# A change to a kernel

A Trainium2 kernel in raw Bass. Each change is traced through the code before it is run; then its result is given, and at the end why.

## The inputs

From the reference program:

~~~python
D_MODEL = 1024
BATCH = 1
SEQ = 256
DEPTH = 1
CTX_LEN = 256
GRID_W = 64
GLA_HEADS = 4
GLA_DK = 128
GLA_DV = 256
GLA_RANK = 16
GLA_TAU = 16.0
GLA_CHUNK = 64
GLA_QK = GLA_HEADS * GLA_DK
GLA_V = GLA_HEADS * GLA_DV
RET_HEADS = 4
RET_DK = 128
RET_DV = 256
RET_CHUNK = 128
RET_QK = RET_HEADS * RET_DK
RET_V = RET_HEADS * RET_DV
ROPE_BASE = 10000.0
N_GROUPS = 4
EXPERTS_PER_GROUP = 8
N_EXPERTS = N_GROUPS * EXPERTS_PER_GROUP
TOP_K = 2
EXPERT_FF = 256
MOE_BLOCK = 128
NORM_EPS = 1e-6
IN_SPLITS = (GLA_QK, GLA_QK, GLA_V, GLA_V, GLA_RANK, GLA_RANK,
             RET_QK, RET_QK, RET_V, RET_V, D_MODEL, D_MODEL)
IN_WIDTH = sum(IN_SPLITS)
HEAD_DIM = 64
ROPE_THETA = 10000.0
EPS = 1e-6
ATTN_SCALE = HEAD_DIM ** -0.5
Q_BLOCK = 128
DSA_HEADS = 8
DSA_Q_RANK = 256
DSA_KV_RANK = 128
IDX_HEADS = 8
IDX_DIM = 64
IDX_SCALE = IDX_HEADS ** -0.5 * IDX_DIM ** -0.5
DSA_TOPK_MAX = 256
NSA_HEADS = 8
NSA_KV_HEADS = 2
NSA_GROUP = NSA_HEADS // NSA_KV_HEADS
CMP_BLOCK = 32
def setup_inputs(seed=0):
    out = dict(first_inputs(seed))
    for name, value in second_inputs(seed + 1).items():
        if name != "x":
            out[name + "_2"] = value
    return out
def setup_inputs(seed=0):
    import zlib
    import numpy as np
    out = dict(_drawn_inputs(seed))
    spreads = {}
    factors = {'b_router_group': 8.0,
     'b_router_expert': 2.759,
     'norm1_g_2': 2.772,
     'dsa_cq_g_2': 3.261,
     'dsa_ckv_g_2': 8.0,
     'idx_k_ln_g_2': 3.867,
     'idx_k_ln_b_2': 4.706,
     'dsa_qn_g_2': 8.0,
     'dsa_kn_g_2': 8.0,
     'nsa_cmp_pe_2': 8.0,
     'nsa_qn_g_2': 8.0,
     'nsa_kn_g_2': 8.0,
     'norm2_g_2': 8.0,
     'mem_norm_g_2': 8.0,
     'xq_norm_g_2': 8.0,
     'xk_norm_g_2': 8.0,
     'norm3_g_2': 9.602}
    for name, (base, spread) in spreads.items():
        noise = np.random.default_rng([zlib.crc32(name.encode()), seed]).standard_normal(out[name].shape)
        drawn = base * np.exp(spread * noise) if base else spread * noise
        out[name] = __import__('jax').numpy.asarray(drawn.astype(out[name].dtype))
    for name, factor in factors.items():
        out[name] = (out[name] * factor).astype(out[name].dtype)
    return out
~~~

## The kernel

This version passes the check below. Parts that the changes do not touch are left out, as marked.

~~~python
import numpy as np
import concourse.bass as bass
from concourse import mybir
from contextlib import ExitStack
F32 = mybir.dt.float32
U32 = mybir.dt.uint32
ALU = mybir.AluOpType
ACT = mybir.ActivationFunctionType
AX = mybir.AxisListType
P = 128
L = 256
NT = L // P
D = 1024
KD = D // P
HEADS, DK, DV = 4, 128, 256
RANK = 16
TAU = 16.0
EPS = 1e-6
# ... lines 19 to 37 left out
TC = TW // KD
# ... lines 39 to 45 left out
    at, where = 0, {}
# ... lines 47 to 54 left out
        at, m = where[name]
# ... lines 56 to 102 left out
    def one(self):
        self.n += 1
        return self.n
# ... lines 106 to 111 left out
    at, where = 0, {}
# ... lines 113 to 118 left out
def plan():
    sums, freed = [], []
    def tile(*names):
        sums.extend(names)
        freed.append(("sum", len(sums)))
# ... lines 124 to 126 left out
    sums.extend(["xkT0", "xkT1"])
    freed.append(("xv", 1))
# ... lines 129 to 153 stand in the diff
    tile("gate0")
    for i in range(8):
        if i < 7:
            sums.append(f"fac{i + 1}")
            tile(f"gate{i + 1}")
# ... lines 159 to 167 stand in the diff
    sums.extend(["g2a", "g2b", "rc"])
    for name in ("mr0", "bg0", "br0", "mg1"):
        pair(name)
    sums.extend(["yt01", "yt00"])
# ... lines 172 to 197 left out
    for p in range(2):
        folded(f"ao{p}")
        freed.extend([(f"ao{p}.3",)] * 2)
    for j in range(2):
        tile(f"xq{j}")
# ... lines 203 to 222 stand in the diff
    colat, ncol = offsets(COLS)
    rowat, nrow = offsets(ROWS)
    st = ExitStack()
    with st:
        def sb(name, shape):
            return st.enter_context(nc.sbuf_tensor(name, shape, F32))
        def sem(name):
            return st.enter_context(nc.semaphore(name))
# ... lines 231 to 250 left out
        hv = sb("hv", [P, 16])
        hr = sb("hr", [P, 16])
        wukv = sb("wukv", [P, 128])
        memkv = sb("memkv", [P, 2048])
# ... lines 255 to 276 left out
        def region(at, *dims):
            n = int(np.prod(dims))
            v = arena[:, at:at + n]
            names = "abcd"[:len(dims)]
            if len(dims) == 1:
                return v
            return v.rearrange("p (%s) -> p %s" % (" ".join(names), " ".join(names)),
                               **{names[k]: dims[k] for k in range(1, len(dims))})
        ident, ones = C("ident"), C("ones")
        hl = hTl[:, :].rearrange("p (k t) -> p k t", k=KD)
        hc = hTc[:, :].rearrange("p (k t) -> p k t", k=KD)
        QK, V, ST, FA, LC, LL, CX, SC, GT = 0, 4096, 8192, 12288, 14336, 16384, 18432, 24576, 25600
# ... lines 289 to 292 left out
        lrT = region(QK + 2048, 512)
        sc32 = region(SC + 512, KD, 32)
        wlr = region(V + 2048, 1024)
# ... lines 296 to 302 stand in the diff
        gv, rv = region(V, NT, HEADS * DV), region(V + 2048, NT, HEADS * DV)
        sg, sr = region(ST, HEADS, 2, DV), region(ST + 2048, HEADS, 2, DV)
        kd_g, kd_r = region(FA, 2, NT, 512), region(LC, 2, NT, 512)
        fac = [region(FA, 2048), region(LC, 2048)]
        gkc, gvc = region(CX, NT, 512), region(CX + 1024, NT, 1024)
        rkc, rvc = region(CX + 3072, NT, 512), region(CX + 4096, NT, 1024)
        folds_l, folds_c = region(ST, 4, 4, P), region(ST + 2048, 4, 4, P)
        parts_l, parts_c = region(SC, 4, 256), region(GT, 4, 256)
# ... lines 311 to 318 left out
        ada2 = region(LL, 4 * TC)
# ... lines 320 to 384 left out
        pair_sum = region(9896, 2, 4)
# ... lines 386 to 391 stand in the diff
        xP = [region(LC + 512 * n, 512) for n in range(XH)]
# ... lines 393 to 395 left out
        ffh = region(LC, 32, L)
        turn_tables = C("decay")[:, 0:1536].rearrange("p (n f i e) -> p n f i e", n=6, f=2, i=NT)
        NSA_Q, DSA_Q, DSA_K, SLC_K, WIN_K, PLAIN = range(6)
        bank = [st.enter_context(nc.psum_tensor(f"bank{k}", [P, 512], F32)) for k in range(8)]
# ... lines 400 to 402 left out
        fsum = region(0, 16, 640)
# ... lines 404 to 410 left out
        rows_in, reload_in, bias_in, nfin_in = sem("rows_in"), sem("reload_in"), sem("bias_in"), sem("nfin_in")
# ... lines 412 to 422 stand in the diff
        head_var, head_root, og_ready = sem("head_var"), sem("head_root"), sem("og_ready")
# ... lines 424 to 441 left out
        raw_ready, raw_act, raw_dve = sem("raw_ready"), sem("raw_act"), sem("raw_dve")
# ... lines 443 to 457 left out
        ff_ready, ffo_done, x_final = sem("ff_ready"), sem("ffo_done"), sem("x_final")
        sig_ready = sem("sig_ready")
        rows_folded, weights_folded, part_ready, part_taken = (
            sem("rows_folded"), sem("weights_folded"), sem("part_ready"), sem("part_taken"))
        act_step, dve_step = sem("act_step"), sem("dve_step")
        TILES = ((0, 128), (128, 384))
        STEPS = 12
        def folded_at(name):
# ... lines 466 to 471 stand in the diff
                at = KV0 + 256 * (kind + 1) + 128 + HD * (p // 2)
# ... lines 473 to 476 left out
        def _(sp):
# ... lines 478 to 523 left out
            with sp.Fori(1, QUADS) as q:
                for h in range(2):
                    for s in range(RING):
# ... lines 527 to 531 left out
                        dst, landed = ((spare[s], spare_loaded[s]), (ring[:, p, :], tile_loaded[p]))[h]
                        sp.dma_start(dst, stream[q * (2 * RING) + (MOE_AT + RING * h + s)]).then_inc(landed, 16)
            sp.wait_ge(over_ready, 1)
            over = sp.value_load(over_i[0:1, 0:1], min_val=0, max_val=1)
            with sp.If(over > 0):
                sp.wait_ge(main.y_ready, 2 * PAIRS)
                with sp.Fori(0, L // CAP - 1) as r:
                    with sp.Fori(0, QUADS) as q:
                        for h in range(2):
                            for s in range(RING):
# ... lines 542 to 546 left out
                                dst, landed = ((spare[s], more_spare[s]), (ring[:, p, :], more_loaded[p]))[h]
                                sp.dma_start(dst, stream[q * (2 * RING) + (MOE_AT + RING * h + s)]).then_inc(landed, 16)
# ... lines 549 to 551 left out
            for b, (i, n) in enumerate(((0, 1), (1, 0), (0, 0), (1, 1))):
                sp.wait_ge(x_final, b + 1)
                sp.dma_start(out[0, P * i:P * i + P, 512 * n:512 * n + 512],
                             hlat[:, i, 512 * n:512 * n + 512]).then_inc(out_done, 16)
# ... lines 556 to 571 stand in the diff
            pool.wait_ge(y_done, 2)
# ... lines 573 to 599 left out
        def _(act):
# ... lines 601 to 604 left out
            def take(name):
                assert NO[name] == taken.n, (name, SUMS[taken.n])
                act.wait_ge(sum_ready, NO[name] + 1)
                return bank[NO[name] % NB]
            def copy(name, dst, func=ACT.Copy, scale=1.0, two=256):
                b = take(name)
                act.activation(dst, b[:, :].rearrange("p (a b) -> p a b", b=two), func, scale=scale).then_inc(sum_taken, 1)
                taken.one()
            def turn_scaled(name, dst, k, gain):
                b = take(name)
                for n in range(2):
                    act.activation(dst[:, 2 * k + n, :], b[:, 256 * n:256 * n + 256], ACT.Copy,
                                   scale=col(gain, 2 * k + n)).then_inc((act_step, sum_taken)[n], 1)
# ... lines 618 to 625 left out
            def row_squares(src, rows, junk=junk):
                for i in rows:
                    act.activation(junk, src[:, i, :], ACT.Square, accum_out=ss[:, i:i + 1]).then_inc(squares, 1)
                    act.wait_ge(squares, sq.one())
            act.wait_ge(cols_in, 16)
            for k in (0, 2):
                act.wait_ge(raw_ready, k + 1)
                for n in range(2):
                    ins = act.activation(mT2[:, 2 * k + n, :], bank[4 + k][:, 256 * n:256 * n + 256], ACT.Copy,
                                         scale=col("mem_norm", 2 * k + n))
# ... lines 636 to 642 stand in the diff
            act.wait_ge(means, 1)
            act.activation(rt[:, 0:2], ms[:, 0:2], ACT.Sqrt).then_inc(roots, 1)
            def copy_rows(name, dst, r):
                b = take(name)
# ... lines 647 to 670 left out
            for k in range(0, KD, 2):
                act.wait_ge(x_ready, k + 1)
                for c, h in ((1, hc), (0, hl)):
                    ins = act.activation(h[:, k, :], bank[(X_AT + k) % NB][:, 256 * (1 - c):256 * (1 - c) + 256], ACT.Identity,
                                         bias=mod1[:, 2 * k + c:2 * k + c + 1],
                                         scale=mod1[:, 16 + 2 * k + c:16 + 2 * k + c + 1])
                ins.then_inc(x_act, 1)
            act.wait_ge(xv_ready, 1)
            for i in range(NT):
                ins = act.activation(vx[:, i, TC:2 * TC], bank[7][:, 256 * i:256 * i + 256], ACT.Copy, scale=rM[:, i:i + 1])
# ... lines 681 to 704 stand in the diff
                for n in range(3):
                    if between and n:
                        between(n)
# ... lines 708 to 718 stand in the diff
            act.wait_ge(sum_taken, taken.n)
            for d in range(2):
                for s in range(2):
# ... lines 722 to 735 stand in the diff
                copy(f"sr{h}", sr[:, h, :, :])
            def decays(h):
                b = take(f"fac{h}")
# ... lines 739 to 743 left out
                act.activation(m[:, 0, :, 0:2], B[:, :, 63:256:128], ACT.Copy, scale=1.0 / TAU).then_inc(act_step, 1)
                step.one()
                act.activation(m[:, 0, 0, 2:3], B[:, 0, 127:128], ACT.Copy, scale=1.0 / TAU).then_inc(act_step, 1)
                step.one()
                act.activation(m[:, 0, 1, 2:3], B[:, 1, 128:129], ACT.Copy, scale=1.0 / TAU).then_inc(act_step, 1)
                act.wait_ge(act_step, step.one())
                act.activation(m[:, 1, :, :], m[:, 0, :, :], ACT.Copy, scale=-1.0).then_inc(act_step, 1)
                act.wait_ge(act_step, step.one())
                for d in range(2):
                    for i in range(2):
                        act.activation(f[:, d, 128 * i:128 * i + 128], B[:, d, 128 * i:128 * i + 128], ACT.Exp,
                                       scale=-1.0 / TAU, bias=m[:, 0, d, i:i + 1]).then_inc(act_step, 1)
                        step.one()
                        act.activation(f[:, d, 256 + 128 * i:384 + 128 * i], B[:, d, 128 * i:128 * i + 128], ACT.Exp,
                                       scale=1.0 / TAU, bias=m[:, 1, d, i:i + 1]).then_inc(act_step, 1)
                        step.one()
                    act.activation(f[:, d, 512:768], B[:, d, :], ACT.Exp, scale=-1.0 / TAU).then_inc(act_step, 1)
# ... lines 761 to 767 left out
                    if d == 0:
                        last.then_inc(act_step, 1)
# ... lines 770 to 778 left out
            for i in range(8):
# ... lines 780 to 783 left out
                if i < 7:
                    if i >= 1:
                        act.wait_ge(values_taken, i)
                    copy(f"gate{i + 1}", gate[(i + 1) % 2], func=ACT.Silu)
                else:
                    preload(ACT.Sqrt)
                    act.wait_ge(head_var, 1)
# ... lines 791 to 797 stand in the diff
                                       ACT.Copy).then_inc((act_step, sum_taken)[g == 3], 1)
                    for _ in range(3):
                        step.one()
                    taken.one()
            hvv = hv[:, :].rearrange("p (h i) -> p h i", h=8)
            def later_rows_scaled(n):
                act.wait_ge(head_var, 2)
                for h in ((0, 1, 2, 3), (4, 5, 6, 7))[n - 1]:
                    act.activation(og[1][:, h, :], og[1][:, h, :], ACT.Copy, scale=hvv[:, h, 1:2]).then_inc(head_root, 1)
            def gates_of(branch, p, between=None):
                s = sig[branch]
                folded(("mg", "mr")[branch] + str(p), [parts_l], [s[:, 0, 0:256]], between)
                act.wait_ge(sum_taken, taken.n)
# ... lines 811 to 816 left out
            for name in ("g1a", "g1b", "mod2"):
                b = take(name)
                if name == "mod2":
                    src = b[:, :].rearrange("p (s n g r) -> p s g n r", s=2, n=2, g=4)[:, :, :, :, 0]
                    dst = mod2[:, :].rearrange("p (s g n) -> p s g n", s=2, g=4)
                    for q in range(2):
                        act.activation(dst[:, q, :, :], src[:, q, :, :], ACT.Copy).then_inc((act_step, sum_taken)[q], 1)
# ... lines 824 to 1147 left out
            raw_turned("ff", 2, hT3, col("norm3", 4))
            raw_turned("ff", 3, hT3, col("norm3", 6))
            half_squares(2)
# ... lines 1151 to 1158 stand in the diff
            t = Count()
            done = Count()
            def tile():
                n = t.n
                pe.wait_ge(tile_loaded[n % RING], 16 * (n // RING + 1))
                t.one()
                return ring[:, n % RING, :].rearrange("p (k n) -> p k n", k=KD)
            def fresh(name):
                n = done.n
                assert NO[name] == n, (name, SUMS[n])
                if n >= NB:
                    pe.wait_ge(sum_taken, n - NB + 1)
                done.one()
                return bank[n % NB]
            def feature_rows(name, w, h):
                b = fresh(name)
                for n in range(2):
                    for k in range(KD):
                        mm = pe.matmul(b[:, 256 * n:256 * n + 256], w[:, k, 128 * n:128 * n + 128], h[:, k, :],
                                       start=(k == 0), stop=(k == KD - 1))
                mm.then_inc(sum_ready, 1)
            def token_rows(name, w, h):
                b = fresh(name)
                for i in range(NT):
                    for k in range(KD):
# ... lines 1184 to 1190 stand in the diff
                    done.one()
                def product(slot, lhs, rhs, start):
                    if start and at + slot >= NB:
                        pe.wait_ge(sum_taken, at + slot - NB + 1)
# ... lines 1195 to 1202 stand in the diff
                product(0, lambda h, f, k: f[:, 3, k, :], w1[:, 4:8, :], True).then_inc(part_ready, 1)
                pe.wait_ge(part_taken, part + 1)
                product(2, lambda h, f, k: h[:, 4 + k, 0:128], w0[:, 4:8, :], False).then_inc(part_ready, 1)
                pe.wait_ge(part_taken, part + 2)
                pe.wait_ge(weights_folded, fold + 1)
                product(0, lambda h, f, k: f[:, 0, k, :], w0[:, 0:4, :], False).then_inc(sum_ready, 1)
                pe.wait_ge(weights_folded, fold + 3)
                product(1, lambda h, f, k: f[:, 1, k, :], w1[:, 4:8, :], True).then_inc(sum_ready, 1)
                pe.wait_ge(part_taken, part + 3)
                product(2, lambda h, f, k: f[:, 2, k, :], w1[:, 0:4, :], True).then_inc(sum_ready, 1)
                pe.wait_ge(weights_folded, fold + 4)
                product(3, lambda h, f, k: h[:, 4 + k, 128:256], w0[:, 4:8, :], True).then_inc(sum_ready, 1)
# ... lines 1215 to 1306 left out
            pe.wait_ge(x_act, 3)
            for k in range(KD):
                pe.wait_ge((x_act, x_dve)[k % 2], k // 2 + 1)
                for j, h in ((0, hc), (1, hl)):
                    mm = pe.matmul(b[32 * j:32 * j + 32, 0:256], w[:, k, 0:32], h[:, k, :],
# ... lines 1312 to 1332 stand in the diff
            pe.wait_ge(consts_in, 16)
            after, before = C("after"), C("before")
            for d in range(2):
                for s in range(2):
# ... lines 1337 to 1339 left out
                    cross = (d == 0 and s == 0) or (d == 1 and s == 1)
                    mm = pe.matmul(b[:, :], tri, la[:, s, d, :], start=True, stop=not cross)
# ... lines 1342 to 1357 stand in the diff
                    b = fresh(f"{name}{h}")
# ... lines 1359 to 1416 left out
            folded("mg0", tile(), tile(), [(hl, folds_h)])
# ... lines 1418 to 1450 left out
            folded("mr0", tile(), tile(), [(hl, folds_h)])
# ... lines 1452 to 1455 left out
            folded("mg1", tile(), tile(), [(hl, folds_h)])
# ... lines 1457 to 1459 left out
            folded("mr1", tile(), tile(), [(hl, folds_h)])
# ... lines 1461 to 1858 left out
            for c in range(4):
# ... lines 1860 to 1862 left out
                        turn_raw(2 + k, bank[4 + 2 * k], bank[5 + 2 * k])
# ... lines 1864 to 1871 stand in the diff
                    mm.then_inc(part_ready, 1)
                return mm
            def ring_of(q):
                n = len(FREED) - 16 + q
# ... lines 1876 to 1882 left out
            def summed_products(q, which):
                w67, w1, w3, w4 = wsum[q % 2]
# ... lines 1885 to 1892 left out
                if 6 in which:
                    product(6, q, fsum[:, q, 384:512], w67[:, 0, :]).then_inc(ffo_done, 1)
# ... lines 1895 to 1914 left out
        def _(dve):
# ... lines 1916 to 1965 left out
            for k in range(1, KD, 2):
# ... lines 1967 to 1971 left out
                ins.then_inc(x_dve, 1)
            dve.tensor_tensor(fcol[:, :], cols_of("norm1"), cols_of("nfin"), ALU.mult).then_inc(fcol_ready, 1)
            def rows_fold(h, f, halves):
                for k, z in halves:
                    W(dve.tensor_tensor(f[:, 0, k:z, :], h[:, k:z, 128:256], h[:, 4 + k:4 + z, 128:256], ALU.add))
                    dve.tensor_tensor(f[:, 2, k:z, :], h[:, k:z, 0:128], h[:, k:z, 128:256], ALU.subtract)
                    W(dve.tensor_tensor(f[:, 1, k:z, :], f[:, 0, k:z, :], h[:, k:z, 0:128], ALU.subtract))
                    ins = dve.tensor_tensor(f[:, 3, k:z, :], h[:, 4 + k:4 + z, 0:128], f[:, 1, k:z, :], ALU.subtract)
                ins.then_inc(rows_folded, 1)
            def weights_fold(name, w0, w1):
                at, part, fold = folded_at(name)
                b11, b21, b12, b22 = w0[:, 0:4, :], w0[:, 4:8, :], w1[:, 0:4, :], w1[:, 4:8, :]
                dve.wait_ge(part_ready, part + 1)
                dve.tensor_tensor(b11, b12, b11, ALU.subtract).then_inc(weights_folded, 1)
                dve.tensor_tensor(b12, b22, b12, ALU.subtract).then_inc(weights_folded, 1)
                dve.wait_ge(part_ready, part + 2)
                dve.wait_ge(weights_folded, fold + 2)
                dve.tensor_tensor(b22, b22, b11, ALU.subtract).then_inc(weights_folded, 1)
                dve.wait_ge(part_ready, part + 3)
                dve.wait_ge(weights_folded, fold + 3)
                dve.tensor_tensor(b21, b22, b21, ALU.subtract).then_inc(weights_folded, 1)
            def ring_tiles(t):
                return [ring[:, (t + n) % RING, :].rearrange("p (k n) -> p k n", k=KD) for n in range(2)]
            def part_banks(at, c):
                return [bank[4 * c + (at + slot) % NB][:, 0:256] for slot in range(4)]
# ... lines 1997 to 2002 stand in the diff
                dve.wait_ge(sum_ready, at + 1)
                dve.wait_ge(part_taken, part + 2)
                for c, p in enumerate(parts):
                    b = part_banks(at, c)
                    S(dve.tensor_tensor(p[:, 1, :], b[0], p[:, 1, :], ALU.subtract))
                    step.one()
                dve.wait_ge(sum_ready, at + 2)
                for c, p in enumerate(parts):
                    b = part_banks(at, c)
                    S(dve.tensor_tensor(p[:, 2, :], b[1], p[:, 0, :], ALU.add))
# ... lines 2013 to 2019 stand in the diff
                    S(dve.tensor_tensor(p[:, 0, :], part_banks(at, c)[2], p[:, 2, :], ALU.add))
# ... lines 2021 to 2034 stand in the diff
            def settle():
                dve.wait_ge(dve_step, step.n)
            def block_of(v, at):
# ... lines 2038 to 2053 stand in the diff
                for s in range(2):
# ... lines 2055 to 2062 stand in the diff
                    dve.tensor_tensor(kd_r[:, d, s, :].rearrange("p (h k) -> p h k", h=HEADS),
                                      rkc[:, s, :].rearrange("p (h k) -> p h k", h=HEADS),
                                      kdec[:, d, s, :].unsqueeze(2).broadcast_to([P, HEADS, DK]),
# ... lines 2066 to 2071 stand in the diff
                q2 = gq[:, h, :].unsqueeze(1).broadcast_to([P, 2, L])
                k2 = gk[:, h, :].unsqueeze(1).broadcast_to([P, 2, L])
# ... lines 2074 to 2076 left out
                for d in range(2):
                    far, near = (128, 0) if d == 0 else (0, 128)
                    dve.tensor_tensor(F[:, d, 768:896], F[:, d, 768:896], gq[:, h, far:far + 128], ALU.mult).then_inc(dve_step, 1)
# ... lines 2080 to 2086 left out
            def ret_factors(i):
# ... lines 2088 to 2094 left out
                dve.tensor_tensor(rqk[:, h, :, :], rqk[:, h, :, :], cs, ALU.mult).then_inc(dve_step, 1)
# ... lines 2096 to 2110 left out
            for i in range(8):
# ... lines 2112 to 2130 left out
                for j in range(NT):
# ... lines 2132 to 2134 left out
                    dve.bn_aggr(mvv[:, i, j, :], stats[:, 6 * j:6 * j + 6]).then_inc(dve_step, 1)
# ... lines 2136 to 2148 left out
                if i == 3:
                    rows_fold(hl, folds_h, ((0, 4),))
# ... lines 2151 to 2162 stand in the diff
            def earlier_rows_scaled(*heads):
                for h in heads:
                    dve.tensor_scalar(og[0][:, h, :], og[0][:, h, :], hvv[:, h, 0:1], None, ALU.mult).then_inc(og_ready, 1)
# ... lines 2166 to 2168 left out
            weights_fold("mg0", *branch_tiles("mg0"))
# ... lines 2170 to 2191 left out
                    folded("mg1", branch_tiles("mg1"), [parts_l], [block_of(sig[0], 0)])
# ... lines 2193 to 2745 left out
            def weight_sums(q):
                n = len(FREED) - 16 + q
                w = ring[:, n % RING, :].rearrange("p (k n) -> p k n", k=2)
                w67, w1, w3, w4 = wsum[q % 2]
                dve.wait_ge(tile_loaded[n % RING], 16 * (n // RING + 1))
                if q >= 2:
                    dve.wait_ge(ffo_done, q - 1)
                dve.tensor_tensor(w3, w[:, 0, 512:1024], w[:, 1, 512:1024], ALU.subtract)
# ... lines 2754 to 2770 stand in the diff
            def contribute(m, i, n, sign, final=False):
# ... lines 2772 to 2800 left out
def column_tile(w, at, width=TC):
    t = np.zeros((P, KD, TC), w.dtype)
    t[:, :, :width] = w[:, at:at + width].reshape(KD, P, width).transpose(1, 0, 2)
    return t.reshape(P, TW)
def row_tile(w, at):
    return w[at:at + 256].reshape(2, P, 1024).transpose(1, 0, 2).reshape(P, TW)
def stream_of(a):
    ada, win = a["w_ada"][0], a["w_in"][0]
    s = [column_tile(a["w_xk_2"][0], 256 * j) for j in range(2)]
# ... lines 2810 to 2821 stand in the diff
        if i < 7:
            s.append(gate_tiles[i + 1])
# ... lines 2824 to 2826 left out
        for w, at in ((win, mga), (win, mga + 1024), (a["w_branch_gla"][0], 0), (a["w_branch_ret"][0], 0)):
# ... lines 2828 to 2833 left out
    at = 0
# ... lines 2835 to 2867 left out
    bias = np.concatenate([ba[2048:3072], ba[5120:6144], a["norm_final"]])
    cvec = np.stack([cl(a["c"][0]), cl(a["c_ctx"])], 2).reshape(P, KD * 2)
    wlr = np.zeros((65, 2048), np.float32)
    for own in range(2):
# ... lines 2872 to 2891 left out
~~~

## The check

Each version is built for the chip and then run in the instruction-level simulator with its race detector on. The run must end, and the outputs must be finite and agree with the reference within bounds. A version can fail by a data race, a semaphore race, a deadlock, NaN or inf, wrong values, a read of memory that it has not written, or a refusal by the build. The simulator fills memory that was never written with NaN and refuses most reads of bytes that still belong to an earlier tile.

## Change 1, to the kernel above

~~~diff
--- before.py
+++ after.py
@@ -129,25 +129,16 @@
     tile("lr")
     def folded(name):
         sums.extend(f"{name}.{n}" for n in range(4))
-    for i, name in enumerate(("gk0", "gq0", "gk1", "gq1")):
-        sums.extend([f"z{i}0", f"z{i}1"])
-        tile(name)
-        if name[1] == "k":
-            freed[-1] = ("gkc.3",)
-    folded("gkc")
-    for p in range(2):
-        folded(f"gv{p}")
-        freed.extend([(f"gv{p}.3",)] * 2)
+    def pair(name):
+        folded(name)
+        freed.extend([(f"{name}.3",)] * 2)
+    tile("gq0")
+    tile("gq1")
+    for name in ("gk", "gv0", "gv1"):
+        pair(name)
     sums.extend(f"e{d}{s}" for d in range(2) for s in range(2))
-    for j in range(2):
-        tile(f"rk{j}")
-        freed[-1] = ("rkc.3",)
-    folded("rkc")
-    for p in range(2):
-        folded(f"rv{p}")
-        freed.extend([(f"rv{p}.3",)] * 2)
-    for j in range(2):
-        tile(f"rq{j}")
+    for name in ("rk", "rv0", "rv1", "rq"):
+        pair(name)
     sums.extend(f"sg{h}" for h in range(HEADS))
     sums.extend(f"sr{h}" for h in range(HEADS))
     sums.append("fac0")
@@ -159,9 +150,6 @@
         if i in AD_AT:
             sums.append(f"ad{AD_AT[i]}")
             freed.extend([("sum", len(sums))] * 4)
-    def pair(name):
-        folded(name)
-        freed.extend([(f"{name}.3",)] * 2)
     pair("mg0")
     sums.extend(["g1a", "g1b", "mod2"])
     sums.extend(f"ot{k}" for k in range(8))
@@ -203,20 +191,24 @@
         sums.append(f"xqT{j}")
     for j in range(2):
         tile(f"xp{j}0", f"xp{j}1")
-    for j in range(16):
+    for j in range(2):
         tile(f"ff{j}")
+    for p in range(1, 8):
+        pair(f"fp{p}")
     freed.extend(("ffo", j + 1) for j in range(16))
     freed = [f if len(f) == 2 else ("sum", sums.index(f[0]) + 1) for f in freed]
     return sums, freed, moe_at, moe_sums
 SUMS, FREED, MOE_AT, MOE_SUMS = plan()
 NO = {name: n for n, name in enumerate(SUMS)}
-FOLDED_ROWS = {"gkc": 1, "gv0": 2, "gv1": 2, "rkc": 2, "rv0": 2, "rv1": 2, "mg0": 3, "mr0": 3, "mg1": 3, "mr1": 3,
+FOLDED_ROWS = {"rq": 2, "gk": 2, "gv0": 2, "gv1": 2, "rk": 2, "rv0": 2, "rv1": 2, "mg0": 3, "mr0": 3, "mg1": 3, "mr1": 3,
                "bg0": 4, "bg1": 4, "br0": 5, "br1": 5, "ao0": 7, "ao1": 7}
+FOLDED_ROWS.update((f"fp{p}", 8) for p in range(1, 8))
 FOLDED = [name[:-2] for name in SUMS if name.endswith(".0")]
 X_AT = NO["xkT1"] + 1
 BRANCH_PAIRS = ("mg0", "mr0", "bg0", "br0", "mg1", "mr1", "bg1", "br1")
 RAW = {"xk": (0, 0, 0), "rt": (4, 2, 2), "pj": (8, 5, 7), "xq": (12, 7, 9), "ff": (16, 11, 13)}
 ADA_AT = len(FREED) + MOE_RING
+FF_AT = len(FREED) - 16 - 16
 AO_AT = len(FREED) - 16 - 16 - 2 - 2 - 4
 def program(nc, stream, cdram, coldram, rowdram, biasdram, x, ctxt, cvec, wlr_d, wr_d, mem, wukv_d, out):
     where, nconst = const_layout()
@@ -296,7 +288,7 @@
         wlr_own = region(V + 3072, 1024)
         ada1 = [hTl[:, :], hTc[:, :], region(V + 2048, TW), region(ST, TW),
                 region(LL, TW), region(LL + TW, TW), region(LL + 2 * TW, TW), region(LL + 3 * TW, TW)]
-        spt = region(FA, 2, 512)
+        spt = region(FA, 2, 2, 512)
         la = region(LC, 4, 2, HEADS * DK)
         gq, gk = region(QK, HEADS, L), region(QK + 1024, HEADS, L)
         rqk = region(QK + 2048, HEADS, 2, L)
@@ -386,6 +378,7 @@
         PCT = region(FA, 16, P)
         oT2 = region(2048, KD, L)
         folds_o, parts_o = region(LC, 4, 4, P), region(LC + 2048, 4, 256)
+        folds_f, parts_f = memkv[:, :].rearrange("p (f k t) -> p f k t", f=4, k=4), region(25088, 4, 256)
         xn3 = region(4608, NT, D)
         hT3 = region(FA, KD, L)
         qx, qxT = region(22528, NT, 512), region(23552, XH, L)
@@ -412,11 +405,12 @@
         sum_ready, sum_taken = sem("sum_ready"), sem("sum_taken")
         ada_ready, rows_ready, adaT_ready, mod_ready = sem("ada_ready"), sem("rows_ready"), sem("adaT_ready"), sem("mod_ready")
         ada_in, xv_ready = [sem("ada_low_in"), sem("ada_high_in")], sem("xv_ready")
-        x_ready, x_act, x_dve, sc_zero = sem("x_ready"), sem("x_act"), sem("x_dve"), sem("sc_zero")
+        x_ready, x_act, x_dve = sem("x_ready"), sem("x_act"), sem("x_dve")
         own_in, r_ready = sem("own_in"), sem("r_ready")
         sc_ready = sem("sc_ready")
         squares, means, roots, normed = sem("squares"), sem("means"), sem("roots"), sem("normed")
-        lr_ones, rows_zero = sem("lr_ones"), sem("rows_zero")
+        cleared = sem("cleared")
+        z_ready, z_read, z_taken = sem("z_ready"), sem("z_read"), sem("z_taken")
         la_ready, ctxk_ready = sem("la_ready"), sem("ctxk_ready")
         factors, scores, scores_taken, values, values_taken = (
             sem("factors"), sem("scores"), sem("scores_taken"), sem("values"), sem("values_taken"))
@@ -466,6 +460,12 @@
             return NO[name + ".0"], 3 * FOLDED.index(name), 4 * FOLDED.index(name)
         def turn_no(m):
             return m + (m >= 6) + (m >= 7)
+        def ff_block(p):
+            return lambda i, n: ffh[:, 4 * p + 2 * n:4 * p + 2 * n + 2, 128 * i:128 * i + 128]
+        def head_block(v):
+            return lambda i, n: v[:, 2 * n:2 * n + 2, 128 * i:128 * i + 128]
+        def halves(b):
+            return b.rearrange("p (n t) -> p n t", n=2)
         def pair_step(s):
             if s < H2:
                 p, kind = divmod(s, 2)
@@ -556,16 +556,16 @@
             sp.wait_ge(out_done, 64)
         @block.gpsimd
         def _(pool):
-            pool.memset(sc32, 0.0).then_inc(sc_zero, 1)
+            pool.memset(sc32, 0.0).then_inc(cleared, 1)
             pool.wait_ge(squares, 2)
             pool.wait_ge(raw_ready, 4)
-            pool.memset(lrT[64:65, :], 1.0).then_inc(lr_ones, 1)
+            pool.memset(lrT[64:65, :], 1.0).then_inc(cleared, 1)
             pool.wait_ge(adaT_ready, 2)
             pool.dma_start(wr[:, :], wr_d).then_inc(small_in, 16)
             pool.dma_start(wukv[:, :], wukv_d).then_inc(small_in, 16)
             pool.dma_start(rows[:, :], rowdram.partition_broadcast(P)).then_inc(rows_in, 16)
             pool.wait_ge(sum_ready, NO["fac3"] + 1)
-            pool.memset(ada2, 0.0).then_inc(rows_zero, 1)
+            pool.memset(ada2, 0.0).then_inc(cleared, 1)
             pool.wait_ge(values, 8)
             pool.dma_start(hlat, x.rearrange("b (i p) d -> p (b i) d", p=P)).then_inc(reload_in, 16)
             pool.dma_start(region(V, 2048), biasdram[0:2048].partition_broadcast(P)).then_inc(bias_in, 16)
@@ -636,7 +636,7 @@
                 ins.then_inc(raw_act, 1)
             act.wait_ge(cv_in, 16)
             act.activation(sc[:, :], cv[:, :], ACT.Silu).then_inc(sc_ready, 1)
-            act.wait_ge(sc_zero, 1)
+            act.wait_ge(cleared, 1)
             act.activation(sc32[:, :, 0:2], cv[:, :].rearrange("p (k c) -> p k c", c=2), ACT.Silu).then_inc(sc_ready, 1)
             preload(ACT.Sqrt)
             row_squares(memx, (0, 1), junk0)
@@ -681,24 +681,6 @@
             b = take("lr")
             act.activation(lrT[0:64, 0:256], b[0:64, 0:256], ACT.Copy).then_inc(sum_taken, 1)
             taken.one()
-            for i in range(4):
-                if i:
-                    act.wait_ge(la_ready, 2 * i)
-                for d in range(2):
-                    b = take(f"z{i}{d}")
-                    act.activation(spt[:, d, :], b[:, :], ACT.Abs).then_inc(act_step, 1)
-                    act.wait_ge(act_step, step.one())
-                    act.activation(la[:, i, d, :], b[:, :], ACT.Relu, scale=-1.0).then_inc(sum_taken, 1)
-                    taken.one()
-                act.activation(spt, spt, ACT.Exp, scale=-1.0).then_inc(act_step, 1)
-                act.wait_ge(act_step, step.one())
-                act.activation(spt, spt, ACT.Ln, bias=1.0).then_inc(act_step, 1)
-                step.one()
-                j = i // 2
-                if i % 2 == 0:
-                    copy(f"gk{j}", gk[:, 2 * j:2 * j + 2, :])
-                else:
-                    copy(f"gq{j}", gq[:, 2 * j:2 * j + 2, :], scale=DK ** -0.5)
             def folded(name, parts, firsts, between=None):
                 at, part, _ = folded_at(name)
                 act.wait_ge(sum_taken, at)
@@ -708,11 +690,27 @@
                     act.wait_ge(part_ready, part + n + 1)
                     for c, (p, first) in enumerate(zip(parts, firsts)):
                         b = bank[4 * c + (at + (2, 0, 2)[n]) % NB][:, 0:256]
+                        if n == 2 and len(first.shape) == 3:
+                            b = halves(b)
                         ins = act.activation((p[:, 0, :], p[:, 1, :], first)[n], b, ACT.Copy)
                     ins.then_inc(part_taken, 1)
                 for _ in range(4):
                     taken.one()
-            folded("gkc", [parts_c], [gkc[:, 0, 0:256]])
+            def softplus(g):
+                if g:
+                    act.wait_ge(la_ready, 4)
+                for n in range(4):
+                    act.wait_ge(z_ready, 4 * g + n + 1)
+                    act.activation(spt[:, n // 2, n % 2, :], bank[4 + n][:, :], ACT.Abs).then_inc(z_read, 1)
+                act.wait_ge(z_read, 4 * g + 4)
+                act.activation(spt, spt, ACT.Exp, scale=-1.0).then_inc(act_step, 1)
+                act.wait_ge(act_step, step.one())
+                act.activation(spt, spt, ACT.Ln, bias=1.0).then_inc(act_step, 1)
+                step.one()
+            for g in range(2):
+                softplus(g)
+                copy(f"gq{g}", gq[:, 2 * g:2 * g + 2, :])
+            folded("gk", [parts_l, parts_c], [head_block(gk)(0, 0), gkc[:, 0, 0:256]])
             for p in range(2):
                 folded(f"gv{p}", [parts_l, parts_c], [v[:, 0, 512 * p:512 * p + 256] for v in (gv, gvc)])
             act.wait_ge(la_ready, 8)
@@ -722,14 +720,11 @@
                     b = take(f"e{d}{s}")
                     act.activation(kd_g[:, d, s, :], b[:, :], ACT.Exp, scale=-1.0 / TAU).then_inc(sum_taken, 1)
                     taken.one()
-            for j in range(2):
-                copy(f"rk{j}", rqk[:, 2 * j:2 * j + 2, 1, :])
-            folded("rkc", [parts_c], [rkc[:, 0, 0:256]])
+            folded("rk", [parts_l, parts_c], [head_block(rqk[:, :, 1, :])(0, 0), rkc[:, 0, 0:256]])
             for p in range(2):
                 folded(f"rv{p}", [parts_l, parts_c], [v[:, 0, 512 * p:512 * p + 256] for v in (rv, rvc)])
+            folded("rq", [parts_l], [head_block(rqk[:, :, 0, :])(0, 0)])
             act.wait_ge(sum_taken, taken.n)
-            for j in range(2):
-                copy(f"rq{j}", rqk[:, 2 * j:2 * j + 2, 0, :])
             for h in range(HEADS):
                 copy(f"sg{h}", sg[:, h, :, :])
             for h in range(HEADS):
@@ -791,7 +786,7 @@
                     act.activation(hr[:, :], hv[:, :], ACT.Sqrt).then_inc(head_root, 1)
                 if i in AD_AT:
                     m = AD_AT[i]
-                    act.wait_ge(rows_zero, 1)
+                    act.wait_ge(cleared, 3)
                     b = take(f"ad{m}")
                     for g in range(4):
                         act.activation(ada2[32 * g:32 * g + 1, TC * m:TC * m + TC], b[32 * g:32 * g + 1, 0:TC],
@@ -1151,8 +1146,15 @@
             half_squares(3)
             act.wait_ge(means, 7)
             act.activation(rt[:, 0:2], ms[:, 0:2], ACT.Sqrt).then_inc(roots, 1)
-            for j in range(16):
+            for j in range(2):
                 copy(f"ff{j}", ffh[:, 2 * j:2 * j + 2, :], func=ACT.Relu)
+            for p in range(1, 8):
+                folded(f"fp{p}", [parts_f], [ff_block(p)(0, 0)])
+                act.wait_ge(sum_taken, NO[f"fp{p}.3"] + 1)
+                f = ffh[:, 4 * p:4 * p + 4, :]
+                act.activation(f, f, ACT.Relu).then_inc(act_step, 1)
+                act.wait_ge(act_step, step.one())
+                act.activation(f, f, ACT.Square).then_inc(ff_ready, 1)
             assert taken.n == len(SUMS)
         @block.tensor
         def _(pe):
@@ -1184,7 +1186,7 @@
                         mm = pe.matmul(b[:, 256 * i:256 * i + 256], h[:, k, 128 * i:128 * i + 128], w[:, k, :],
                                        start=(k == 0), stop=(k == KD - 1))
                 mm.then_inc(sum_ready, 1)
-            def folded(name, w0, w1, acts):
+            def folded(name, w0, w1, acts, features=False):
                 at, part, fold = folded_at(name)
                 assert at == done.n
                 for _ in range(4):
@@ -1195,8 +1197,13 @@
                     for c, source in enumerate(acts):
                         b = bank[4 * c + (at + slot) % NB][:, 0:256]
                         for k in range(4):
-                            mm = pe.matmul(b, lhs(*source, k), rhs[:, k, :], start=(start and k == 0), stop=(k == 3),
-                                           skip_group_check=True)
+                            if features and c == 0:
+                                for n in range(2):
+                                    mm = pe.matmul(b[:, 128 * n:128 * n + 128], rhs[:, k, 128 * n:128 * n + 128], lhs(*source, k),
+                                                   start=(start and k == 0 and n == 0), stop=(k == 3), skip_group_check=True)
+                            else:
+                                mm = pe.matmul(b, lhs(*source, k), rhs[:, k, :], start=(start and k == 0), stop=(k == 3),
+                                               skip_group_check=True)
                     return mm
                 product(2, lambda h, f, k: h[:, k, 0:128], w0[:, 0:4, :], True).then_inc(part_ready, 1)
                 pe.wait_ge(rows_folded, FOLDED_ROWS[name])
@@ -1312,21 +1319,20 @@
                                    start=(k == 0), stop=(k == KD - 1), skip_group_check=True)
             mm.then_inc(sum_ready, 1)
             pe.wait_ge(own_in, 32)
-            pe.wait_ge(lr_ones, 1)
+            pe.wait_ge(cleared, 2)
             pe.wait_ge(sum_taken, NO["lr"] + 1)
-            key_tiles = []
-            for i in range(4):
-                for d in range(2):
-                    b = fresh(f"z{i}{d}")
-                    own = (wlr, wlr_own)[i // 2]
-                    pe.matmul(b[:, :], lrT[0:65, 128 * (i % 2):128 * (i % 2) + 128], own[0:65, 512 * d:512 * d + 512],
-                              start=True, stop=True).then_inc(sum_ready, 1)
-                w = tile()
-                feature_rows(("gk0", "gq0", "gk1", "gq1")[i], w, hl)
-                if i % 2 == 0:
-                    key_tiles.append(w)
             latents, context = (hl, folds_l), (hc, folds_c)
-            folded("gkc", *key_tiles, [context])
+            for g in range(2):
+                for n in range(4):
+                    i, d = divmod(4 * g + n, 2)
+                    own = (wlr, wlr_own)[g]
+                    if g:
+                        pe.wait_ge(z_taken, n + 1)
+                    pe.matmul(bank[4 + n][:, :], lrT[0:65, 128 * (i % 2):128 * (i % 2) + 128],
+                              own[0:65, 512 * d:512 * d + 512], start=True, stop=True).then_inc(z_ready, 1)
+                feature_rows(f"gq{g}", tile(), hl)
+            pe.wait_ge(z_taken, 8)
+            folded("gk", tile(), tile(), [latents, context], features=True)
             for p in range(2):
                 folded(f"gv{p}", tile(), tile(), [latents, context])
             pe.wait_ge(la_ready, 8)
@@ -1342,16 +1348,10 @@
                     if cross:
                         mm = pe.matmul(b[:, :], ones, la[:, other, d, :], start=False, stop=True)
                     mm.then_inc(sum_ready, 1)
-            key_tiles = []
-            for j in range(2):
-                w = tile()
-                feature_rows(f"rk{j}", w, hl)
-                key_tiles.append(w)
-            folded("rkc", *key_tiles, [context])
+            folded("rk", tile(), tile(), [latents, context], features=True)
             for p in range(2):
                 folded(f"rv{p}", tile(), tile(), [latents, context])
-            for j in range(2):
-                feature_rows(f"rq{j}", tile(), hl)
+            folded("rq", tile(), tile(), [latents], features=True)
             for name, kd, v, n in (("sg", kd_g, gvc, 4), ("sr", kd_r, rvc, 8)):
                 pe.wait_ge(ctxk_ready, n)
                 for h in range(HEADS):
@@ -1864,8 +1864,9 @@
                 raw_turned("ff", c)
                 mm = feature_chunk(b, w, hT3, c)
             mm.then_inc(sum_ready, 1)
-            for j in range(1, 16):
-                feature_rows(f"ff{j}", tile(), hT3)
+            feature_rows("ff1", tile(), hT3)
+            for p in range(1, 8):
+                folded(f"fp{p}", tile(), tile(), [(hT3, folds_f)], features=True)
             def product(m, q, lhs, rhs):
                 mm = pe.matmul(prod[m][:, :], lhs, rhs, start=(q == 0), stop=(q == 15))
                 if q == 15 and m != 6:
@@ -1997,6 +1998,8 @@
             def folded(name, tiles, parts, dsts):
                 weights_fold(name, *tiles)
                 blocks_summed(name, parts, dsts)
+            def like(v, d):
+                return halves(v) if len(d.shape) == 3 else v
             def blocks_summed(name, parts, dsts, between=None):
                 at, part, fold = folded_at(name)
                 dve.wait_ge(sum_taken, at)
@@ -2013,7 +2016,8 @@
                     step.one()
                 settle()
                 for c, (p, dst) in enumerate(zip(parts, dsts)):
-                    ins = dve.tensor_tensor(dst(0, 1), part_banks(at, c)[0], p[:, 2, :], ALU.add)
+                    d = dst(0, 1)
+                    ins = dve.tensor_tensor(d, like(part_banks(at, c)[0], d), like(p[:, 2, :], d), ALU.add)
                 ins.then_inc(sum_taken, 1)
                 dve.wait_ge(sum_ready, at + 3)
                 for c, p in enumerate(parts):
@@ -2021,14 +2025,16 @@
                     step.one()
                 settle()
                 for c, (p, dst) in enumerate(zip(parts, dsts)):
-                    ins = dve.tensor_tensor(dst(1, 1), p[:, 1, :], p[:, 0, :], ALU.add)
+                    d = dst(1, 1)
+                    ins = dve.tensor_tensor(d, like(p[:, 1, :], d), like(p[:, 0, :], d), ALU.add)
                 ins.then_inc(sum_taken, 2)
                 if between:
                     dve.wait_ge(sum_taken, at + 3)
                     between()
                 dve.wait_ge(sum_ready, at + 4)
                 for c, (p, dst) in enumerate(zip(parts, dsts)):
-                    ins = dve.tensor_tensor(dst(1, 0), p[:, 0, :], part_banks(at, c)[3], ALU.subtract)
+                    d = dst(1, 0)
+                    ins = dve.tensor_tensor(d, like(p[:, 0, :], d), like(part_banks(at, c)[3], d), ALU.subtract)
                 ins.then_inc(sum_taken, 1)
             def S(ins):
                 return ins.then_inc(dve_step, 1)
@@ -2038,16 +2044,26 @@
                 return lambda i, n: v[:, i, at + 256 * n:at + 256 * n + 256]
             dve.wait_ge(x_act, 4)
             dve.wait_ge(x_dve, 4)
+            rows_fold(hl, folds_l, ((0, 4),))
+            def gates_begun(g):
+                for n in range(4):
+                    i, d = divmod(4 * g + n, 2)
+                    dve.wait_ge(z_read, 4 * g + n + 1)
+                    dve.tensor_scalar(la[:, i, d, :], bank[4 + n][:, :], -1.0, 0.0, ALU.mult, ALU.max).then_inc(z_taken, 1)
+            def gates_added(g):
+                dve.wait_ge(z_taken, 4 * g + 4)
+                dve.wait_ge(act_step, 2 * g + 2)
+                for n in range(4):
+                    i, d = divmod(4 * g + n, 2)
+                    dve.tensor_tensor(la[:, i, d, :], la[:, i, d, :], spt[:, n // 2, d, :], ALU.add).then_inc(la_ready, 1)
+            first = 5
+            gates_begun(0)
             rows_fold(hc, folds_c, ((0, 4),))
-            for n in range(8):
-                i, d = divmod(n, 2)
-                dve.wait_ge(sum_taken, NO[f"z{i}{d}"] + 1)
-                dve.wait_ge(act_step, 4 * i + 4)
-                dve.tensor_tensor(la[:, i, d, :], la[:, i, d, :], spt[:, n % 2, :], ALU.add).then_inc(la_ready, 1)
-                if n == 3:
-                    rows_fold(hl, folds_l, ((0, 4),))
-            first = 5
-            folded("gkc", [ring_tiles(first)[0], ring_tiles(first + 2)[0]], [parts_c], [block_of(gkc, 0)])
+            gates_added(0)
+            gates_begun(1)
+            weights_fold("gk", *ring_tiles(first + 2))
+            gates_added(1)
+            blocks_summed("gk", [parts_l, parts_c], [head_block(gk), block_of(gkc, 0)])
             for p in range(2):
                 folded(f"gv{p}", ring_tiles(first + 4 + 2 * p), [parts_l, parts_c], [block_of(gv, 512 * p), block_of(gvc, 512 * p)])
             for d in range(2):
@@ -2055,8 +2071,8 @@
                     dve.wait_ge(sum_taken, NO[f"e{d}{s}"] + 1)
                     dve.tensor_tensor(kd_g[:, d, s, :], kd_g[:, d, s, :], gkc[:, s, :], ALU.mult).then_inc(ctxk_ready, 1)
             dve.wait_ge(consts_in, 16)
-            folded("rkc", ring_tiles(first + 8), [parts_c], [block_of(rkc, 0)])
-            dve.wait_ge(sum_taken, NO["rkc.3"] + 1)
+            folded("rk", ring_tiles(first + 8), [parts_l, parts_c], [head_block(rqk[:, :, 1, :]), block_of(rkc, 0)])
+            dve.wait_ge(sum_taken, NO["rk.3"] + 1)
             kdec = C("kdec").rearrange("p (d s h) -> p d s h", d=2, s=2)
             for d in range(2):
                 for s in range(2):
@@ -2066,6 +2082,7 @@
                                       ALU.mult).then_inc(ctxk_ready, 1)
             for p in range(2):
                 folded(f"rv{p}", ring_tiles(first + 10 + 2 * p), [parts_l, parts_c], [block_of(rv, 512 * p), block_of(rvc, 512 * p)])
+            folded("rq", ring_tiles(first + 14), [parts_l], [head_block(rqk[:, :, 0, :])])
             def gla_factors(h):
                 dve.wait_ge(sum_taken, NO[f"fac{h}"] + 1)
                 F = fac[h % 2].rearrange("p (d s) -> p d s", d=2)
@@ -2151,12 +2168,11 @@
             dve.wait_ge(values_taken, 8)
             hvv = hv[:, :].rearrange("p (h i) -> p h i", h=8)
             dve.tensor_tensor(hvv[:, 0:4, :], mvv[:, 0:4, :, 0], mvv[:, 0:4, :, 0], ALU.mult).then_inc(dve_step, 1)
+            step.one()
+            dve.tensor_scalar(hvv[:, 4:8, :], mvv[:, 4:8, :, 1], EPS, None, ALU.add).then_inc(dve_step, 1)
             dve.wait_ge(dve_step, step.one())
-            dve.tensor_tensor(hvv[:, 0:4, :], hvv[:, 0:4, :], mvv[:, 0:4, :, 1], ALU.add).then_inc(dve_step, 1)
-            dve.wait_ge(dve_step, step.one())
-            dve.tensor_copy(hvv[:, 4:8, :], mvv[:, 4:8, :, 1]).then_inc(dve_step, 1)
-            dve.wait_ge(dve_step, step.one())
-            dve.tensor_scalar(hv[:, :], hv[:, :], EPS, None, ALU.add).then_inc(head_var, 1)
+            dve.scalar_tensor_tensor(hvv[:, 0:4, :], hvv[:, 0:4, :], EPS * DK, mvv[:, 0:4, :, 1],
+                                     ALU.add, ALU.add).then_inc(head_var, 1)
             dve.wait_ge(head_root, 1)
             dve.reciprocal(hv[:, :], hr[:, :]).then_inc(head_var, 1)
             dve.wait_ge(head_var, 2)
@@ -2754,17 +2770,29 @@
                 dve.tensor_tensor(w4, w[:, 1, 0:512], w[:, 0, 0:512], ALU.subtract)
                 dve.tensor_tensor(w1, w[:, 0, 0:512], w[:, 1, 512:1024], ALU.add)
                 dve.tensor_tensor(w67, w[:, :, 0:512], w[:, :, 512:1024], ALU.add).then_inc(weights_folded, 1)
-            for j in range(16):
+            def squares_summed(p):
+                f = ffh[:, 4 * p:4 * p + 4, :].rearrange("p (j n) t -> p j n t", j=2)
+                s = fsum[:, 2 * p:2 * p + 2, :]
+                dve.wait_ge(ff_ready, p + 2)
+                dve.tensor_tensor(s[:, :, 0:256], f[:, :, 0, :], f[:, :, 1, :], ALU.add)
+                dve.tensor_tensor(s[:, :, 256:384], f[:, :, 0, 0:128], f[:, :, 1, 128:256], ALU.add)
+                dve.tensor_tensor(s[:, :, 384:512], f[:, :, 0, 128:256], f[:, :, 0, 0:128], ALU.subtract)
+                dve.tensor_tensor(s[:, :, 512:640], f[:, :, 1, 0:128], f[:, :, 1, 128:256], ALU.subtract).then_inc(rows_folded, 2)
+            dve.wait_ge(raw_act, RAW["ff"][1] + 4)
+            dve.wait_ge(raw_dve, RAW["ff"][2] + 4)
+            rows_fold(hT3, folds_f, ((0, 4),))
+            for j in range(2):
                 dve.wait_ge(sum_taken, NO[f"ff{j}"] + 1)
                 f = ffh[:, 2 * j:2 * j + 2, :]
                 dve.tensor_tensor(f, f, f, ALU.mult).then_inc(ff_ready, 1)
-                dve.wait_ge(ff_ready, j + 1)
-                dve.tensor_tensor(fsum[:, j, 0:256], f[:, 0, :], f[:, 1, :], ALU.add)
-                dve.tensor_tensor(fsum[:, j, 256:384], f[:, 0, 0:128], f[:, 1, 128:256], ALU.add)
-                dve.tensor_tensor(fsum[:, j, 384:512], f[:, 0, 128:256], f[:, 0, 0:128], ALU.subtract)
-                dve.tensor_tensor(fsum[:, j, 512:640], f[:, 1, 0:128], f[:, 1, 128:256], ALU.subtract).then_inc(rows_folded, 1)
-                if j >= 14:
-                    weight_sums(j - 14)
+            for p in range(1, 8):
+                weights_fold(f"fp{p}", *ring_tiles(FF_AT + 2 * p))
+                squares_summed(p - 1)
+                blocks_summed(f"fp{p}", [parts_f], [ff_block(p)])
+                if p == 7:
+                    weight_sums(0)
+                    weight_sums(1)
+                    squares_summed(7)
             for q in range(2, 16):
                 weight_sums(q)
             last = {}
@@ -2810,12 +2838,8 @@
     s += [column_tile(a["w_xv_2"][0], 256 * j) for j in range(2)]
     s.append(column_tile(win, 3072, 32))
     gqa, gka, gva, gga, rqa, rka, rva, rga, mga = 0, 512, 1024, 2048, 3104, 3616, 4128, 5152, 6176
-    for j in range(2):
-        s += [column_tile(win, gka + 256 * j), column_tile(win, gqa + 256 * j)]
-    s += [column_tile(win, gva + 256 * j) for j in range(4)]
-    s += [column_tile(win, rka + 256 * j) for j in range(2)]
-    s += [column_tile(win, rva + 256 * j) for j in range(4)]
-    s += [column_tile(win, rqa + 256 * j) for j in range(2)]
+    for at, n in ((gqa, 2), (gka, 2), (gva, 4), (rka, 2), (rva, 4), (rqa, 2)):
+        s += [column_tile(win, at + 256 * j) for j in range(n)]
     gate_tiles = [column_tile(win, gga + 256 * i if i < 4 else rga + 256 * (i - 4)) for i in range(8)]
     s.append(gate_tiles[0])
     for i in range(8):
~~~

### Trace

1. The hunks in order.
- `plan`: the z sums go; gk, rk, rq become folded pairs; ff2 to ff15 become fp1 to fp7; `pair` moves up.
- `FOLDED_ROWS` gains rq, gk (2) and fp (8); `FF_AT` is new.
- `spt` doubles to FA..FA+2048; `folds_f` in `memkv` and `parts_f` at 25088..26112 are new.
- Semaphores: `cleared` replaces `sc_zero`, `lr_ones`, `rows_zero`; `z_ready`, `z_read`, `z_taken` are new.
- Helpers `ff_block`, `head_block`, `halves`.
- Pool: three memsets increment `cleared`; the waits are 1 (act), 2 (pe), 3 (act).
- Act: `softplus` on banks 4 to 7; the gq copy loses `DK ** -0.5`; folded gk, rk, rq, fp; Relu and Square on `ffh`.
- Pe: `features` matmuls; z matmuls into banks 4 to 7.
- Dve: `like`, `gates_begun`, `gates_added`, EPS * DK, `squares_summed`, `rows_fold(hT3, ...)`.
- `stream_of`: order gq, gk, gv, rk, rv, rq.

2. Semaphore `cleared`. Can different increments meet `act.wait_ge(cleared, 1)`? The second memset sits behind `pool.wait_ge(squares, 2)`, and `squares` comes from `row_squares(memx, ...)`, which act issues after its wait on `cleared`. So 1 means the first memset. The third memset waits on `sum_ready` for fac3, which pe produces long after `pe.wait_ge(cleared, 2)`. Values 1, 2 and 3 each name one memset.

3. The z banks, first write. For g = 0, pe writes banks 4 to 7 without `fresh`. Act last read bank 7 at `vx ... bank[7]`, before its lr copy on the same queue; pe waits `sum_taken >= NO["lr"] + 1`. Act's x reads also precede that copy. `part_banks` uses `4 * c + (at + slot) % NB`, which fits NB = 4. `bank[(X_AT + k) % NB]` then lies in banks 0 to 3, whatever X_AT is. Pe also waited on `x_dve` up to 4 in the lr loop. The old readers are ordered.

4. The z banks, readers. Act waits `z_ready >= 4g+n+1`, runs Abs and increments `z_read`. Dve waits `z_read >= 4g+n+1` before its `tensor_scalar` on the same bank, so act and dve never share a bank at once; the Trainium skill, "PSUM — Partial Sum Buffer", counts even two readers as a collision. For g = 1, n = 0..3, pe waits `z_taken` 1..4. Before gk's context products in banks 4 to 7, pe waits `z_taken >= 8`. The op has one PSUM input and an fp32 SBUF output: legal. max(-z, 0) equals the old Relu with scale -1.

5. `spt` and `la`. Exp waits `z_read >= 4g+4`; Ln waits `act_step`. The old wait `4 * i + 4` shows `act_step` at 0 on entry, so the new counts are 1, 2 for g = 0 and 3, 4 for g = 1, matching `act_step >= 2g+2`. The second round of Abs waits `la_ready >= 4`, after dve's four reads of `spt`. `spt` now overlaps `kd_g`, which act writes after `act.wait_ge(la_ready, 8)`. Earlier users of FA+1024..FA+2048 are not printed.

6. Deadlock around gk? Dve order: folds_l, begun(0), folds_c, added(0), begun(1), `weights_fold("gk")`, added(1), `blocks_summed`. Act order: softplus(0), copy gq0, softplus(1), copy gq1, folded gk. Pe: z0, gq0, z1, gq1, gk. `weights_fold` waits `part_ready` part+1 to part+3. The third needs `part_taken >= part+1` from act's folded, which follows softplus(1) and copy gq1. Softplus(1) needs `la_ready` 4, given by added(0) earlier. No cycle forms. `rows_folded` reaches 2 after both folds, as "gk": 2 asks. Ring tiles: gq at 5, 6; gk at 7, 8 (`first + 2`); gv 9 to 12; rk 13, 14; rv 15 to 18; rq 19, 20 (`first + 14`). This matches the stream.

7. `folds_l` moved earlier. It occupies ST..ST+2048, which `ada1` uses as `region(ST, TW)`. The write follows `x_act >= 4`, whose activations need `mod1`, the result of the ada products; the old `folds_c` write stood at the same point. That chain orders it.

8. `features` matmuls. The stationary `rhs[:, k, 128n:128n+128]` and moving `lhs` give [feature, token] in columns 128n. `start` is set only at k = 0, n = 0. The PSUM page says that this clears the bits of the whole bank and that a later group on disjoint columns overwrites where bits are clear: the allowed idiom. With start False (second product in slot 2, later slot 0) both halves accumulate. Destination `head_block(v)(i, n)` takes heads 2n, 2n+1 and tokens 128i, shape [128, 2, 128], matching `halves`. The transposed sums are elementwise and keep the algebra.

9. Scale. q is now larger by sqrt(128), so the GLA head output o grows by the same factor. The normaliser becomes mean² + var + EPS * DK, which is DK times the old value. The factor cancels exactly, provided every GLA term is linear in `gq`; the printed factor lines multiply by `gq` once. Lines 761 to 767 and 2074 to 2076 are left out.

10. `hv` waits. The two first ops raise `dve_step` by 2, the wait covers both, and `scalar_tensor_tensor` increments `head_var`. All of `hv` is written before Sqrt.

11. The ff phase. FF_AT is the index of ff0, so fp p uses tiles FF_AT+2p and +1; FREED keeps 16 entries there. `ff_ready`: dve gives 1, 2; act gives p+2 for p = 1..7. Can act's increment overtake dve's? Act's Square for p = 1 follows `sum_taken >= NO["fp1.3"] + 1`, produced by dve after both squares. `squares_summed(0)` waits 2, `squares_summed(7)` waits 9. Act's `first` write into `ffh` precedes Relu on its queue; dve's `blocks_summed` p+1 writes other columns. Is act's own first write ordered before Relu? It increments `part_taken` part+3; pe waits on it before slot 2's last product, whose `sum_ready` leads to dve's `sum_taken`. Ordered.

12. `rows_folded`. With ao at 7, `rows_fold(hT3, ...)` gives 8, and eight increments of 2 end at 24. The old code ended at 7 + 16 = 23. The pe waits that go with `summed_products` are left out and untouched by the diff. If they use base 7 + q + 1, value 8+q must cover `fsum[q]`: for q = 0 value 8 is only the fold. However, pe reaches them after fp7, which follows squares_summed(0..5) through `weights_folded`; q = 14, 15 would wait 22, 23: 22 is met by squares_summed(6), while `fsum[14]` is written by squares_summed(7). Pe's `weights_folded` wait for q ≥ 2 comes from `weight_sums(q)`, which dve issues after squares_summed(7), so later reads trail it. Whether another unprinted increment lies between is not shown.

13. `weights_folded` base for `weight_sums` grows with FOLDED; the pe side is not printed. `parts_f` spans 25088..26112; not all of its earlier users and of those of `memkv` are printed, and the first writes follow `raw_act`, `raw_dve` and `part_ready` of the ff phase, after xp.

14. Weighing. No printed line gives a certain fault. The riskiest new access is pe's read of `fsum` under the shifted `rows_folded` count, closed as far as printed by `weight_sums(q)` following `squares_summed(7)`; second is the reuse of banks 4 to 7, closed by `pe.wait_ge(z_taken, 8)`. The version is expected to pass.

Verdict before the run: it passes the check (chance of passing: 62 in 100).

### Result

The version passed the check. It also gave the right result on a Trainium2 chip.

## Why change 1 passed

A near version failed with a data race:

~~~text
PsumBankConflict: PSUM bank conflict (core 0): Activation READ(bank4) and the earlier DVE READ(bank4) both use PSUM bank 4, partitions 0-31, and nothing orders them: the earlier instruction is DVE instruction #34 and engine Activation is only synchronized with DVE instructions through #28.
Prior Instruction I-8198 : DVE TensorScalarPtr wait:S[z_ready]>=1 out=[dt.float32@arena_set+14336:[[26624, 128], [1, 512]]] in=[dt.float32@bank4_set:[[512, 128], [1, 512]], -1, 0] op0=AluOpType.mult reverse0=False op1=AluOpType.max reverse1=False apply_transpose=False is_tensor_scalar_addr=False is_scalar_tensor_tensor=False is_tensor_tensor_scan=False negate_second_output=False  update:S[z_taken]++1
[cut]
~~~

From that version to this one:

~~~diff
--- before.py
+++ after.py
@@ -1328,10 +1328,8 @@
                     own = (wlr, wlr_own)[g]
                     if g:
-                        pe.wait_ge(z_read, n + 1)
                         pe.wait_ge(z_taken, n + 1)
                     pe.matmul(bank[4 + n][:, :], lrT[0:65, 128 * (i % 2):128 * (i % 2) + 128],
                               own[0:65, 512 * d:512 * d + 512], start=True, stop=True).then_inc(z_ready, 1)
                 feature_rows(f"gq{g}", tile(), hl)
-            pe.wait_ge(z_read, 8)
             pe.wait_ge(z_taken, 8)
             folded("gk", tile(), tile(), [latents, context], features=True)
@@ -2051,5 +2049,5 @@
                 for n in range(4):
                     i, d = divmod(4 * g + n, 2)
-                    dve.wait_ge(z_ready, 4 * g + n + 1)
+                    dve.wait_ge(z_read, 4 * g + n + 1)
                     dve.tensor_scalar(la[:, i, d, :], bank[4 + n][:, :], -1.0, 0.0, ALU.mult, ALU.max).then_inc(z_taken, 1)
             def gates_added(g):
~~~

The change moves the z products into `bank[4 + n]` and gives each bank two readers: act's `ACT.Abs` and dve's `tensor_scalar(la[:, i, d, :], bank[4 + n][:, :], -1.0, 0.0, ALU.mult, ALU.max)`. The deciding rule comes from the Trainium skill, "PSUM — Partial Sum Buffer": two engines on one bank and quadrant at once collide, a read against a read included.

In the near version dve waited on `z_ready`, as act does, so one matmul released both readers and nothing ordered them. The message names that pair: the prior instruction I-8198 is the `TensorScalarPtr` with `wait:S[z_ready]>=1`, reading `bank4_set` with -1, 0, mult and max, against an Activation read of bank4, the Abs for g = 0, n = 0 (the Abs for g = 1 follows `act.wait_ge(la_ready, 4)` and is ordered after that dve read). By the same page such a collision raises an error on trn2 and readers can get wrong data; no chip run of the near version is shown.

The passing version has `dve.wait_ge(z_read, 4 * g + n + 1)`. Act's Abs increments `z_read` on completion, so each bank goes pe, act, dve in turn. Since `z_taken` now implies `z_read`, pe needs only `pe.wait_ge(z_taken, n + 1)` before rewriting a bank and `pe.wait_ge(z_taken, 8)` before gk's context products; both `z_read` waits on pe could go.

The trace in hindsight. Step 4 decided it: it tied the `z_read` wait to the rule on two readers. Step 14 ranked these banks second and cited only `z_taken`.

Step 11 holds: slot 2's last product follows the printed `pe.wait_ge(part_taken, part + 3)`.

Step 3 inferred NB = 4; steps 5, 7, 9, 12 and 13 rested on left-out lines, step 12 on a guessed base of 7. The run shows no fault from the shifted `rows_folded` count, `parts_f`, `memkv` or the `EPS * DK` scaling; it does not print NB or the count of 24, which stay inferred.

To carry over. When a change splits the evacuation of one PSUM bank and quadrant between ScalarE and VectorE, check that the second reader is ordered after the first reader's completion (here by a wait on its completion semaphore) and not merely after the matmul's. Then the next writer may wait on the last reader alone.
